# Adaptive-norm block: neighborhood attention with SSD mixer, then gated short convolution

A Trainium2 kernel in Tile, and a series of changes to it. Each change is traced through the code, then its result is given.

The kernel normalises and modulates 256 rows of `x` and 256 of `cx`, projects them by `w_in`, and runs 16 attention heads and 8 SSD groups before `w_out`, a second norm, a gated short convolution and `sc_out`. SP streams weight blocks into `raw` buffers; ACT and DVE split those that `weight` queues into a high and a low F32R part, and PE sums the products of these parts in eight PSUM banks. The work is written as Python generators, and `pump` and `force` choose which one emits next from the times that `Plan` predicts and from conditions on emitted work, such as `got` and `attn`. The lists `free_t`, `free_h`, `free_b` and `free_r` lend out fixed buffers at build time. On the chip, engines and DMA queues are ordered by semaphores generated from each instruction's reads and writes of the same tile.

## The inputs

The reference program's inputs, by name, type and shape:

~~~text
x: float32 [1, 256, 2048]
c: float32 [1, 2048]
ctx: float32 [1, 256, 2048]
c_ctx: float32 [2048]
ada_w: float32 [2, 2048, 6144]
ada_b: float32 [2, 6144]
norm_g: float32 [2, 2048]
na_ssd_w_in: float32 [1, 2048, 14400]
ssd_conv_w: float32 [1, 5, 4096]
ssd_conv_b: float32 [1, 4096]
ssd_a_log: float32 [1, 2, 32]
ssd_dt_bias: float32 [1, 2, 32]
ssd_d: float32 [1, 32]
ssd_norm_g: float32 [1, 2048]
q_norm_g: float32 [1, 128]
k_norm_g: float32 [1, 128]
na_rpb: float32 [1, 16, 15, 31]
na_ssd_w_out: float32 [1, 4096, 2048]
sc_w_in: float32 [1, 2048, 8192]
sc_conv_w: float32 [1, 3, 2048]
sc_w_out: float32 [1, 2048, 2048]
~~~

## The kernel

This version passes the check below. Parts that the changes do not touch are left out, as marked.

~~~python
from collections import defaultdict, deque
from contextlib import ExitStack
import concourse.bass as bass
import concourse.tile as tile
from concourse import mybir
from concourse._compat import with_exitstack
F32 = mybir.dt.float32
F32R = mybir.dt.float32r
AF = mybir.ActivationFunctionType
ALU = mybir.AluOpType
AX = mybir.AxisListType
D = 2048
KB = 16
EPS = 1e-6
COL_Q, COL_G, COL_Z, COL_K, COL_V, COL_X = 0, 2048, 4096, 6144, 8192, 10240
COL_B, COL_C, COL_DT = 12288, 13312, 14336
_off = {}
_n = 0
for _name, _w in (("c", 16), ("cc", 16), ("g0", 16), ("ab0", 48), ("g1", 16), ("ab1", 48), ("cw", 160), ("cb", 32),
                  ("sg", 16), ("qg", 1), ("kg", 1), ("scw", 48), ("dtb", 1), ("alog", 1), ("dcol", 16)):
    _off[_name] = (_n, _n + _w)
    _n += _w
NSMALL, NFIRST = _n, 96
_coff = {}
_n = 0
for _name, _w in (("ident", 128), ("sel", 2), ("mhalf", 32), ("strip", 384), ("mask", 64)):
    _coff[_name] = (_n, _n + _w)
    _n += _w
NCONST, CFIRST = _n, 162
class Plan:
    NAMES = {"PE": "PE", "DVE": "DVE", "Activation": "ACT", "Pool": "POOL", "SP": "SP"}
    RATE = 270.0
    def __init__(self):
        self.t = dict.fromkeys(("PE", "DVE", "ACT", "POOL", "SP"), 0.0)
        self.w, self.r, self.last = defaultdict(float), defaultdict(float), defaultdict(float)
        self.dma = 0.0
        self.pool = (0.0, 0.0)
    def keys(self, ap):
        a, n = ap.ap, ap.tensor.name
        if type(ap.tensor).__name__ == "Tile" and not n.startswith("dram"):
            lo = ap.offset % a[0][0] if a[0][0] else ap.offset
            hi = lo + sum(abs(s) * (c - 1) for s, c in a[1:])
            return [(n, u) for u in range(lo // 128, hi // 128 + 1)]
        if n.startswith("in_") or n.startswith("out_"):
            return []
        hi = ap.offset + sum(abs(s) * (c - 1) for s, c in a)
        return [(n, u) for u in range(ap.offset // 256, hi // 256 + 1)]
    def ready(self, aps):
        return max((self.w[k] for a in aps for k in self.keys(a)), default=0.0)
    @staticmethod
    def size(a):
        n = 1
        for _, c in a.ap[1:]:
            n *= c
        return n
# ... lines 56 to 78 left out
    def psum(aps):
        return any(a.tensor.name.startswith("bank") for a in aps)
    def add(self, b):
        i = b.ins
        e, op = self.NAMES[str(i.engine).split(".")[-1]], i.opcode
        ins = [x.bass_ap for x in i.ins if hasattr(x, "bass_ap")]
        outs = [x.bass_ap for x in i.outs if hasattr(x, "bass_ap")]
        ki, ko = [k for a in ins for k in self.keys(a)], [k for a in outs for k in self.keys(a)]
        s = self.t[e]
        for k in ki:
            s = max(s, self.w[k] + 60)
        for k in ko:
            s = max(s, 0.0 if e == "PE" else self.w[k] + 60, self.r[k] + 60)
        if op == "DMACopy":
            n = 4
            for _, c in outs[0].ap:
                n *= c
            self.t[e] = s + 450
            if e == "SP":
                self.dma = max(self.dma, s + 1000) + n / self.RATE
                done = free = self.dma + 1000
            else:
                done = free = max(self.dma, s + 1000) + n / self.RATE + 2500
        else:
            d, lat = self.cost(e, op, i, ins, outs)
            if e == "DVE" and not self.psum(ins + outs) and self.pool[0] <= s < self.pool[1]:
                s = self.pool[1]
            if e == "POOL":
                self.pool = (s, s + d)
            self.t[e] = s + d
            free, done = s + d, s + d + lat
        for k in ki:
            self.r[k] = max(self.r[k], free)
            self.last[k[0]] = max(self.last[k[0]], free)
        for k in ko:
            self.w[k] = done
            self.last[k[0]] = max(self.last[k[0]], done)
        return b
class Task:
    def __init__(self, gen, tmps=0, halves=0):
        self.gen, self.tmps, self.halves, self.cond, self.on = gen, tmps, halves, None, False
@with_exitstack
def kernel_body(ctx: ExitStack, tc, x, cx, ada0, ada_w, ada_b, w_in, w_out, sc_in, sc_out, rpb, small, const,
                       strict, rows, out):
    nc = tc.nc
    PS = bass.MemoryType.PSUM
    sb = ctx.enter_context(tc.tile_pool(name="sb", bufs=1))
    pj = ctx.enter_context(tc.tile_pool(name="pj", bufs=1, space=PS))
    dr = ctx.enter_context(tc.tile_pool(name="dr", bufs=1, space=bass.MemoryType.DRAM))
    ctx.enter_context(tc.manual_schedule())
    V, S, G, T, DMA = nc.vector, nc.scalar, nc.gpsimd, nc.tensor, nc.sync
    DMA2 = nc.scalar
    plan = Plan()
    E = plan.add
    def st(shape, tag, dt=F32, name=None):
        return sb.tile(list(shape), dt, tag=tag, name=name or tag, bufs=1)
    def drt(shape, name):
        return dr.tile(list(shape), F32, name="dram_" + name)
    NTMP, NHALF, NRAW, NW = 9, 9, 5, 3
    free_t = [st([128, 512], f"tmp{k}") for k in range(NTMP)]
    free_h = [st([128, 256], f"half{k}") for k in range(NHALF)]
    free_b = [pj.tile([128, 512], F32, tag=f"bank{k}", name=f"bank{k}", bufs=1) for k in range(8)]
    free_r = [st([128, 1024], f"raw{k}") for k in range(NRAW)]
    WH = [st([128, 1024], f"wH{k}", F32R) for k in range(NW)]
    WL = [st([128, 1024], f"wL{k}", F32R) for k in range(NW)]
    KT, QT, Vt, gt = st([128, 4, 512], "KT", F32R), st([128, 4, 256], "QT", F32R), st([128, 4, 512], "Vt"), st([128, 4, 256], "gt")
    KL, QL = st([128, 4, 512], "KL", F32R), st([128, 4, 256], "QL", F32R)
    sz, xtm, yi = st([128, 4, 256], "sz"), st([128, 2, 512], "xtm"), st([128, 4, 256], "yi")
    PT = [st([128, 4, 256], f"PT{k}") for k in range(2)]
    spare = [t.rearrange("p a b -> p (a b)") for t in (PT[0], PT[1], xtm, yi)]
    free_r += spare
    spare_names = {t.tensor.name for t in spare}
    def take(pool):
        b = min(pool, key=lambda a: plan.last[a.tensor.name])
        pool[:] = [a for a in pool if a is not b]
        return b
    tmp, half, raw_ = (lambda: take(free_t)), (lambda: take(free_h)), (lambda: take(free_r))
    two = lambda ap: ap.rearrange("p (a b) -> p a b", a=2)
    four = lambda ap: ap.rearrange("p (a b) -> p a b", a=4)
    def mm(o, l, r, start, stop):
        E(T.matmul(o, l, r, start=start, stop=stop, skip_group_check=True))
    def turn(o, i):
        k = i.shape[0]
        E(T.transpose(o, i, ident if k == 128 else ident[:k, :k]))
    urgent, side, back = [], [], []
    got = set()
    HOR = ((urgent, 4500.0), (side, 2500.0), (back, 1500.0))
    budget = [NTMP, NHALF]
    reserve = [0]
    def spawn(q, gen, tmps=0, halves=0):
        q.append(Task(gen, tmps, halves))
    def cap(task, tmps, halves):
        budget[0] += task.tmps - tmps
        budget[1] += task.halves - halves
        task.tmps, task.halves = tmps, halves
# ... lines 174 to 194 left out
    def grow(task):
        _, t, h = task.cond
        if t - task.tmps > budget[0] or h - task.halves > budget[1]:
            return False
        cap(task, t, h)
        return True
# ... lines 201 to 225 left out
    def sweep(q):
        q[:] = [t for t in q if t.cond != "end"]
    hold = [False]
    halfsplit = []
    def pump():
        splits_try()
        again = True
        while again:
            again = False
            for q, hor in HOR[:2] if hold[0] else HOR:
# ... lines 236 to 247 left out
                if again:
                    break
    def force(ok, qs=(urgent, side)):
        pump()
        while not ok():
            best = None
            for q in qs:
                for task in list(q):
                    if not begin(task):
                        continue
                    if task.cond == "end":
                        sweep(q)
                        continue
                    eng, f, nb = task.cond
                    if eng in ("if", "grow"):
                        if not (f() if eng == "if" else f - task.tmps <= budget[0] and nb - task.halves <= budget[1]):
                            continue
                        when_ = 0.0
                    else:
                        if len(free_b) < nb:
                            continue
                        when_ = max(plan.t["ACT" if eng == "AQ" else eng], plan.ready(f))
                    if best is None or when_ < best[0]:
                        best = (when_, q, task)
            if best is None:
                raise RuntimeError("nothing to emit: " + str([(k, t.on, t.cond if t.cond is None else t.cond[0],
                                   t.gen.__name__) for k, q in enumerate((urgent, side, back)) for t in q]) + str(budget)
                                   + str(len(free_b)))
            if best[2].cond[0] == "grow":
                grow(best[2])
            run(best[1], best[2])
            sweep(best[1])
            pump()
    def banks(n):
        force(lambda: len(free_b) >= n)
        return [take(free_b) for _ in range(n)]
    def bank():
        return take(free_b)
    def give(pool, *bs):
        pool.extend(bs)
    W_ = lambda eng, *aps, nb=0: (eng, aps, nb)
    when = lambda f: ("if", f, 0)
    sm = st([128, NSMALL], "small")
    E(DMA2.dma_start(sm[:, :NFIRST], small[:, :NFIRST]))
    cs_ = st([128, NCONST], "const")
    E(DMA2.dma_start(cs_[:, :CFIRST], const[:, :CFIRST]))
    P_ = lambda n: sm[:, _off[n][0]:_off[n][1]]
    C_ = lambda n: cs_[:, _coff[n][0]:_coff[n][1]]
    ident, strip, mask, mhalf = C_("ident"), C_("strip"), C_("mask"), C_("mhalf")
    U, ONES, L = strip[:, 0:128], strip[:, 128:256], strip[:, 256:384]
    loads, wq = deque(), deque()
    pos = dict(load=0, split=0, use=0)
    RAW, HL = {}, {}
    onload = {}
    later = deque()
    started = [False]
    ngem = [0]
    def issue():
        while (loads or later) and (free_r or (loads and callable(loads[0]))):
            if loads and callable(loads[0]):
                loads.popleft()()
                continue
            if later and (not loads or (ngem[0] < loads[0][7] and len(RAW) - ngem[0] >= 5 - loads[0][7])):
                kind, key, w, r0, nb, c0, n = later.popleft()
                ngem[0] += 1
            elif loads:
                kind, key, w, r0, nb, c0, n, _ = loads.popleft()
            else:
                return
            raw = raw_()
            v = raw[:, :nb * n].rearrange("p (b c) -> p b c", b=nb)
            if w is ada0:
                E(DMA.dma_start(raw, ada0[r0]))
            else:
                E(DMA.dma_start(v, w[r0:r0 + nb * 128, c0:c0 + n].rearrange("(b p) c -> p b c", p=128)))
            RAW[key] = (raw, v)
    nw = [0]
    room = [2]
    def weight(w, r0, nb, c0, n):
        loads.append(("w", nw[0], w, r0, nb, c0, n, room[0]))
        nw[0] += 1
    lows = deque()
    def split():
        k = pos["split"]
        raw, v = RAW.pop(k)
        nb, n = v.shape[1], v.shape[2]
        if n == 64:
            while lows:
                low_part()
            W = WH[k % NW].rearrange("p (b c) -> p b c", b=nb)
            E(S.copy(W[:, :, :64], v))
            E(V.tensor_tensor(out=W[:, :, 64:], in0=v, in1=W[:, :, :64].bitcast(F32), op=ALU.subtract))
            HL[k] = (W, None)
            pos["split"] += 1
            give_raw(raw)
            issue()
            return
        H = WH[k % NW][:, :nb * n].rearrange("p (b c) -> p b c", b=nb)
        Lo = WL[k % NW][:, :nb * n].rearrange("p (b c) -> p b c", b=nb)
        E(S.copy(H, v))
        lows.append((k, H, Lo, v, raw))
        pos["split"] += 1
    def low_part():
        k, H, Lo, v, raw = lows.popleft()
        E(V.tensor_tensor(out=Lo, in0=v, in1=H.bitcast(F32), op=ALU.subtract))
        HL[k] = (H, Lo)
        give_raw(raw)
        issue()
    def lows_try():
        while lows and not hold[0] and plan.ready([lows[0][1]]) <= max(plan.t["PE"], plan.t["DVE"]) + 200:
            low_part()
# ... lines 359 to 371 left out
    def splits_try():
        if hold[0]:
            return
        lows_try()
        while pos["split"] < pos["use"] + NW and pos["split"] in RAW:
            if plan.ready([RAW[pos["split"]][1]]) > max(plan.t["PE"], plan.t["ACT"]) + 300:
                return
            split()
            lows_try()
    def use(ahead=0):
        k = pos["use"] + ahead
        while pos["split"] <= k:
# ... lines 384 to 387 left out
            split()
        while k not in HL:
            low_part()
        splits_try()
        return HL.pop(k)
    def used():
        pos["use"] += 1
        splits_try()
    def q_ada(j, *parts):
        for part in range(2):
            if parts and part not in parts:
                continue
            for q in range(4):
                loads.append(("a", ("ada", j, part, q), ada0, 8 * j + 4 * part + q, 4, 0, 256, 2))
    def q_proj(w, c0, nc_, rows=D):
        room[0] = 2 if w is w_in and c0 >= COL_K else 1
        nb = 1024 // nc_
        for r0 in range(0, rows, nb * 128):
            weight(w, r0, nb, c0, nc_)
    def give_raw(raw):
        if not (spare_names and started[0] and raw.tensor.name in spare_names):
            free_r.append(raw)
    def later_loads():
        started[0] = True
        free_r[:] = [a for a in free_r if a.tensor.name not in spare_names]
        for n in range(16):
            lay = 0 if n < 4 else 1
            c0 = 4096 + n * 512 if n < 4 else (n - 4) * 512
            for k in range(8):
                later.append(("g", ("gem", n, k), ada_w[lay], k * 256, 2, c0, 512))
    CK, CV, CQ, CG = (lambda a: COL_K + a * 512), (lambda a: COL_V + a * 512), (lambda a: a * 512), (lambda a: COL_G + a * 512)
    cpad = st([128, KB, 32], "Btm", name="cpad")
# ... lines 420 to 427 left out
    def w_seg(j, *cs):
        for c in cs:
            weight(w_in, j * 256, 2, c(0), 512)
# ... lines 431 to 468 left out
    def rstd(o, s, n, eps, w):
        E(V.tensor_scalar(out=o, in0=s, scalar1=1.0 / n, scalar2=eps, op0=ALU.mult, op1=ALU.add))
        E(G.tensor_tensor(out=o, in0=o, in1=mhalf[:, :w], op=ALU.pow))
    XS = {}
    ssq = st([128, 16], "ssq")
    def x_load(t):
        src = x if t < 2 else cx
        r0 = (t % 2) * 128
        for q in range(4):
            xt = st([128, 512], f"hH{4 * t + q}", name=f"xs{4 * t + q}")
            E(DMA.dma_start(xt, src[r0:r0 + 128, q * 512:(q + 1) * 512]))
            XS[4 * t + q] = xt
# ... lines 481 to 523 left out
    def x_gen(c):
        ts = (2 * c, 2 * c + 1)
        for t in ts:
            yield from x_norm(t)
            if c:
                yield from x_pair(0, (t,))
        for k2 in range(c, KB // 2):
            yield from x_pair(k2, ts)
    hH, hL = [None] * KB, [None] * KB
    def mm_act(ps, actH, actL, H, Lo, first, last):
        for t in range(len(ps)):
            tt = slice(t * 128, (t + 1) * 128)
            o = ps[t][:, :H.shape[-1]]
            mm(o, actH[:, tt], H, first, False)
            mm(o, actH[:, tt], Lo, False, False)
            mm(o, actL[:, tt], H, False, last)
            pump()
# ... lines 541 to 552 left out
    def mm_both(ps, act, H, Lo, first, last):
        for b, o in enumerate(ps):
            bb = slice(b * 128, (b + 1) * 128)
            mm(o, H[:, bb], act, first, False)
            mm(o[:, :256], Lo[:, bb], act[:, :256], False, last)
            if b % 2:
                pump()
    def chunk(kb0, kind, ps, first, last, lhs=None):
        H, Lo = use()
        nb = H.shape[1]
        for j in range(nb):
            kb = kb0 + j
            aH, aL = (hH[kb], hL[kb]) if lhs is None else lhs(kb)
            f, l = first and j == 0, last and j == nb - 1
            if kind == "act":
                mm_act(ps, aH, aL, H[:, j], Lo[:, j], f, l)
            elif kind == "both":
                mm_both(ps, aH, H[:, j], Lo[:, j], f, l)
            else:
                mm_ws(ps, aH, aL, H[:, j], Lo[:, j], kind, f, l)
        used()
# ... lines 574 to 730 left out
    def kv(j, key, t, HLo):
        ps, = banks(1)
        rows_(j, key, t, ps, HLo, True, True)
        spawn(urgent, part_gen(j, key, t, pars[key][t], ps))
    def b_part(j):
        H, Lo = use()
        for k in range(2):
            mm_ws(psB0, hH[2 * j + k], hL[2 * j + k], H[:, k], Lo[:, k], 512, j == 0 and k == 0, j == 7 and k == 1)
        used()
    for j in range(8):
# ... lines 741 to 764 left out
        else:
# ... lines 766 to 773 left out
            b_part(j)
    force(lambda: all(("part", 7, key, t) in got for key in "KV" for t in range(4)), (urgent,))
    got.add(("V", 0))
    cwh = st([128, 160], "cwh")
# ... lines 778 to 784 left out
    rpbs = drt([16, 64, 320], "rpbs")
    E(DMA.dma_start(rpbs, bass.AP(tensor=rpb.tensor, offset=76, ap=[[465, 16], [0, 64], [1, 320]])))
    dcol = P_("dcol")
    for b_ in bias:
        E(G.memset(b_[:, 2, :], 0.0))
    mixd = drt([32, 128, 256], "mixd")
    mH = [None] * 32
    def put_mix(i, o):
        if free_rows[0] > i % 16:
            yield W_("ACT", o)
            hl = st([128, 2, 256], f"hH{i}" if i < 16 else f"hL{i - 16}", F32R, name=f"mix{i}")
            E(S.copy(hl[:, 0], o))
            yield W_("DVE", hl[:, 0])
            E(V.tensor_tensor(out=hl[:, 1], in0=o, in1=hl[:, 0].bitcast(F32), op=ALU.subtract))
            mH[i] = hl
            give(free_h, o)
            return
        yield W_("AQ", o)
        E(DMA2.dma_start(mixd[i], o))
        give(free_h, o)
        written.add(i)
    written = set()
    attn = [0]
    def kq_gen(key, a, ps, nt, stat, dst, low, banked):
# ... lines 809 to 818 left out
        def norm(t):
            kn = kns[t] = tmp()
            E(V.tensor_tensor(out=four(kn), in0=ps[t].rearrange("p (h d) -> p h d", h=4),
                              in1=stat[:, 4 * t:4 * t + 4].unsqueeze(2).to_broadcast([128, 4, 128]), op=ALU.mult))
            if banked:
                give(free_b, ps[t])
# ... lines 825 to 828 left out
        for t in range(nt):
            yield W_("PE", kns[t], nb=1)
            pt = bank()
            for h in range(4):
                turn(pt[:, h * 128:(h + 1) * 128], kns[t][:, h * 128:(h + 1) * 128])
            o = slice(t * 128, (t + 1) * 128)
            yield W_("ACT", pt)
            if key == "K":
                give(free_t, kns[t])
                E(S.copy(dst[:, :, o], four(pt)))
                yield W_("DVE", dst[:, :, o])
                E(V.tensor_tensor(out=low[:, :, o], in0=four(pt), in1=dst[:, :, o].bitcast(F32), op=ALU.subtract))
            else:
                E(S.mul(dst[:, :, o], four(pt), gqk))
                yield W_("DVE", dst[:, :, o])
                E(V.scalar_tensor_tensor(out=low[:, :, o], in0=four(pt), scalar=gqk, in1=dst[:, :, o].bitcast(F32),
                                         op0=ALU.mult, op1=ALU.subtract))
                give(free_t, kns[t])
            give(free_b, pt)
        got.add((key, a))
    def v_gen(a, ps):
        yield when(lambda: not (attn[0] < 8 * a))
        for t in range(4):
            on_dve = a == 3 and t % 2
            yield W_("DVE" if on_dve else "ACT", ps[t])
            E(V.tensor_copy(Vt[:, t, :], ps[t]) if on_dve else S.copy(Vt[:, t, :], ps[t]))
            give(free_b, ps[t])
        got.add(("V", a))
    def silu2_gen(key, a, ps, dst, ok):
        yield when(lambda: ok())
        for b in range(2):
            yield W_("ACT", ps[b])
            th = tmp()
            E(S.activation(th, ps[b], AF.Tanh, scale=0.5))
            yield W_("DVE", th)
            E(V.scalar_tensor_tensor(out=dst[:, 2 * b:2 * b + 2, :].rearrange("p b c -> p (b c)"), in0=th, scalar=1.0,
                                     in1=ps[b], op0=ALU.add, op1=ALU.mult))
            give(free_t, th)
            give(free_b, ps[b])
        got.add((key, a))
    b0 = rpbs[0, :, :]
    PHL, VHL = [], [st([128, 4, 128], f"V{k}", F32R) for k in "HL"]
    s4s = [st([128, 8], f"s4_{k}") for k in range(4)]
    def head_gen(a, h):
        hd = 4 * a + h
        bt, s4 = bias[hd % 2], s4s[hd % 4]
        yield when(lambda: hd < 2 or ("pv", hd - 2) in got)
        yield W_("SP")
        for r in range(4):
            E(DMA.dma_start(bt[64 * (r % 2):64 * (r % 2) + 64, r // 2, :].rearrange("p (a b) -> p a b", a=4),
                            bass.AP(tensor=b0.tensor, offset=b0.offset + hd * 64 * 320 + (7 - r) * 31 - 61,
                                    ap=[[319, 64], [31, 4], [1, 64]])))
        yield W_("DVE", bt)
        bv = bt[:, 0:2, :].rearrange("p q (r c) -> p (q r) c", c=64)
        E(V.tensor_tensor(out=bv, in0=bv, in1=mask.unsqueeze(1).to_broadcast([128, 8, 64]), op=ALU.add))
        sps = {}
        def score(qt):
            ps = bank()
            o = slice(qt * 128, (qt + 1) * 128)
            mm(ps, QT[:, h, o], KT[:, h, :], True, False)
            mm(ps, QT[:, h, o], KL[:, h, :], False, False)
            mm(ps, QL[:, h, o], KT[:, h, :], False, True)
            return ps
        def top(qt, ps):
            sp = sps[qt] = tmp()
            E(V.tensor_tensor_reduce(out=two(sp), in0=two(ps), in1=bt[:, 1:3, :] if qt else bt[:, 0::2, :], scale=1.0,
                                     scalar=-3.0e38, op0=ALU.add, op1=ALU.max, accum_out=s4[:, qt:qt + 1]))
# ... lines 896 to 898 left out
            E(S.activation(sp, sp, AF.Exp, bias=s4[:, 2 + qt:3 + qt], scale=1.0, accum_out=s4[:, 4 + qt:5 + qt]))
        def scale_(qt):
            sp = sps[qt]
            E(V.reciprocal(s4[:, 6 + qt:7 + qt], s4[:, 4 + qt:5 + qt]))
            E(V.tensor_scalar(out=sp, in0=sp, scalar1=s4[:, 6 + qt:7 + qt], scalar2=0.5, op0=ALU.mult, op1=ALU.mult))
        def trans(qt):
            pt = bank()
            for kt in range(4):
                turn(pt[:, kt * 128:(kt + 1) * 128], sps[qt][:, kt * 128:(kt + 1) * 128])
            give(free_t, sps[qt])
            return pt
        yield when(lambda: ("K", a) in got and ("Q", a) in got)
        yield ("grow", 2, 0)
        yield W_("PE", KL[:, h, :], QL[:, h, :], nb=1)
# ... lines 913 to 917 left out
        yield W_("DVE", p1)
        yield from top(1, p1)
        yield W_("DVE", sps[0])
        scale_(0)
        yield W_("DVE", sps[1])
        scale_(1)
        yield when(lambda: hd < 1 or ("pv", hd - 1) in got)
        if not PHL:
            PHL.extend(st([128, 4, 256], f"PT{k}", F32R, name=f"P{'HL'[k]}") for k in range(2))
        PH, PL = PHL
        for qt in range(2):
            o = slice(qt * 128, (qt + 1) * 128)
            yield W_("PE", sps[qt], nb=1)
            pt = trans(qt)
            yield W_("ACT", pt)
            E(S.copy(PH[:, :, o], four(pt)))
            yield W_("DVE", PH[:, :, o])
            E(V.tensor_tensor(out=PL[:, :, o], in0=four(pt), in1=PH[:, :, o].bitcast(F32), op=ALU.subtract))
            give(free_b, pt)
        yield ("cap", 0, 0)
        yield when(lambda: ("V", a) in got and ("G", a) in got)
        yield ("grow", 0, 1)
        yield W_("ACT", Vt)
        VH, VL = VHL
        vh = Vt[:, :, h * 128:(h + 1) * 128]
        E(S.copy(VH, vh))
        yield W_("DVE", VH)
        E(V.tensor_tensor(out=VL, in0=vh, in1=VH.bitcast(F32), op=ALU.subtract))
        yield W_("PE", PL, VL, nb=1)
        po = bank()
        for kt in range(4):
            mm(po[:, :256], VH[:, kt], PH[:, kt, :], kt == 0, False)
            mm(po[:, :256], VH[:, kt], PL[:, kt, :], False, False)
            mm(po[:, :256], VL[:, kt], PH[:, kt, :], False, kt == 3)
        got.add(("pv", hd))
        yield W_("DVE", po)
        o = half()
        E(V.tensor_tensor(out=o, in0=po[:, :256], in1=gt[:, h, :], op=ALU.mult))
        give(free_b, po)
        attn[0] += 2
        yield from put_mix(hd, o)
    dtl, csl, wst, wl = st([128, 2, 64], "dtl"), st([128, 2, 64], "csl"), st([128, 2, 64], "wst"), st([128, 64], "wl")
    ncs, ebc = st([128, 2, 64], "ncs"), st([128, 64], "ebc")
    csr, exr = drt([64, 256], "csr"), drt([64, 256], "exr")
    def dt_gen(ps):
        f, b = slice(0, 32), slice(32, 64)
        per = lambda ap: ap.unsqueeze(1).to_broadcast([128, 4, 64])
        tt, rw = tmp(), half()
        E(DMA.dma_start(rw[:, :128], rows[0].partition_broadcast(128)))
        yield W_("ACT", ps)
        E(S.copy(tt, ps))
        give(free_b, ps)
        yield W_("PE", tt, nb=1)
# ... lines 971 to 1062 left out
    def conv_end(acc_, th, o):
        E(V.scalar_tensor_tensor(out=o, in0=th, scalar=1.0, in1=acc_, op0=ALU.add, op1=ALU.mult))
# ... lines 1065 to 1184 left out
    def group_gen(s, gi):
# ... lines 1186 to 1192 left out
        CB = tmp()
# ... lines 1194 to 1249 left out
        for b in range(2):
# ... lines 1251 to 1257 left out
            E(S.activation(sq, y, AF.Square))
            ys.append(y)
            sqs.append(sq)
        ssd_done[0] += 1
        yield W_("DVE", sqs[1])
        E(V.tensor_tensor(out=sqs[0], in0=sqs[0], in1=sqs[1], op=ALU.add))
        give(free_h, sqs[1])
        yield ("cap", 0, 3)
        yield W_("PE", sqs[0], nb=1)
        pst = bank()
        for t in range(2):
            mm(pst[:, t:t + 1], sqs[0][:, t * 128:(t + 1) * 128], ONES[:, :1], t == 0, True)
        give(free_h, sqs[0])
        yield ("cap", 0, 3)
        yield W_("DVE", pst)
        r2 = r2s[g % 2]
        E(V.tensor_scalar(out=r2, in0=pst[:, 0:2], scalar1=1.0 / 256, scalar2=4 * EPS, op0=ALU.mult, op1=ALU.add))
        give(free_b, pst)
        E(G.tensor_tensor(out=r2, in0=r2, in1=mhalf[:, :2], op=ALU.pow))
        yield W_("PE", r2, nb=1)
        Rb = bank()
        for t in range(2):
            turn(Rb[:, t * 128:(t + 1) * 128], r2[:, t:t + 1].to_broadcast([128, 128]))
        yield W_("DVE", Rb)
        for b in range(2):
            i = 2 * g + b
            o = ys[b]
            E(V.scalar_tensor_tensor(out=o, in0=o, scalar=P_("sg")[:, i:i + 1], in1=Rb[:, :256], op0=ALU.mult, op1=ALU.mult))
        give(free_b, Rb)
        yield ("cap", 0, 2)
        for b in range(2):
# ... lines 1289 to 1291 left out
    spawn(urgent, kq_gen("K", 0, parK, 4, statk, KT, KL, False), 4)
    spawn(urgent, kq_gen("Q", 0, psQ, 2, statq, QT, QL, True), 2)
    def do_g(a, nxt):
        psG = banks(2)
        proj(512, 256, psG, nxt)
        spawn(urgent, silu2_gen("G", a, psG, gt, lambda: attn[0] >= 8 * a and (a or ("K", 0) in got)), 1)
    def do_ssd(s, nxt):
        if s:
            psB = banks(2)
            proj(256, 512, psB, 1)
            spawn(urgent, make_b(s, psB), 3)
        psC, = banks(1)
        proj(256, 256, [psC], 4)
        spawn(urgent, make_c(s, psC), 0, 2)
        psX = banks(4)
        proj(512, 512, psX, 2)
        for gi in range(2):
            spawn(urgent, make_x(s, gi, psX[2 * gi:2 * gi + 2]), 3)
        psZ = banks(2)
        proj(512, 256, psZ, nxt)
        spawn(urgent, silu2_gen("Z", s, psZ, sz, lambda: ssd_done[0] >= 2 * s and ("K", 0) in got), 1)
        for gi in range(2):
            spawn(side, group_gen(s, gi), 4, 4)
# ... lines 1315 to 1319 left out
    for k in range(2):
        W, _ = use()
# ... lines 1322 to 1328 left out
    def do_qk(a, nxt):
        psQ = banks(2)
        proj(512, "act", psQ, 4)
        spawn(urgent, kq_gen("Q", a, psQ, 2, statq, QT, QL, True), 2)
        psK = banks(4)
        proj(512, "act", psK, nxt)
        spawn(urgent, kq_gen("K", a, psK, 4, statk, KT, KL, True), 4)
        for h in range(4):
            spawn(side, head_gen(a, h))
    def do_gv(a, nxt):
        do_g(a, 4)
        psV = banks(4)
        proj(512, "act", psV, nxt, a == 3)
        spawn(urgent, v_gen(a, psV))
    for a in range(1, 3):
        do_qk(a, 2)
        do_gv(a, 2)
        do_ssd(a, 2)
    do_qk(3, 2)
    do_ssd(3, 2)
    def mix_gen(ip):
        pair = (2 * ip, 2 * ip + 1)
        yield when(lambda: all(i in written or mH[i] is not None for i in pair) and free_rows[0] > (2 * ip + 1) % 16)
        pair = [i for i in pair if mH[i] is None]
        if not pair:
            return
        i0, n = pair[0], len(pair)
        yield W_("AQ", mixd[i0:i0 + n])
        mx = tmp()
        m3 = two(mx)
        E(DMA2.dma_start(m3[:, :n], mixd[i0:i0 + n].rearrange("b p c -> p b c")))
        yield W_("ACT", mx)
        for j, i in enumerate(pair):
            hl = st([128, 2, 256], f"hH{i}" if i < 16 else f"hL{i - 16}", F32R, name=f"mix{i}")
            E(S.copy(hl[:, 0], m3[:, j]))
            E(V.tensor_tensor(out=hl[:, 1], in0=m3[:, j], in1=hl[:, 0].bitcast(F32), op=ALU.subtract))
            mH[i] = hl
        give(free_t, mx)
    def mixes(k):
        for ip in order[k::3]:
            yield from mix_gen(ip)
    for k in range(3):
        spawn(urgent, mixes(k), 1)
# ... lines 1372 to 1376 left out
    at = [0]
    def res_gen(k, c0, ps):
        cols = slice(c0, c0 + 512)
        yield when(lambda: n_back[0] >= 3)
        yield W_("SP", mrow[0:1])
        g2 = []
# ... lines 1383 to 1388 left out
        for t in range(2):
            gb, xr = g2[t]
            yield when(lambda: x1 and (k in passed or ("rows", k, t) in got))
            yield W_("DVE", ps[t], gb)
            E(V.tensor_tensor(out=gb, in0=ps[t], in1=gb, op=ALU.mult))
# ... lines 1394 to 1401 left out
            got.add(("sq", k, t))
        done.append(k)
    A1 = st([128, KB], "A1")
    S1 = M1[:, 0]
    r1 = st([128, 2], "r1")
    h1 = {}
    rb1 = []
    late = [None] * 8 + \
        [xtm[:, k // 2, (k % 2) * 256:(k % 2) * 256 + 256] for k in range(4)] + [yi[:, k, :] for k in range(4)]
    held = {}
    def turn_gen():
        yield when(lambda: n_back[0] >= 11.5 and attn[0] == 32 and ssd_done[0] == 8)
        for k in range(2):
            pt = st([128, 4, 256], f"PT{k}", name=f"late{k}")
            late[4 * k:4 * k + 4] = [pt[:, q, :] for q in range(4)]
        E(V.scalar_tensor_tensor(out=A1, in0=M1[:, 1], scalar=1.0, in1=P_("g1"), op0=ALU.add, op1=ALU.mult))
        for kp in range(0, KB, 2):
            yield when(lambda: ("x1", kp // 4) in got and (kp < 8 or len(passed) == 4))
            yield W_("PE", x1[0][:, kp * 128:(kp + 2) * 128], x1[1][:, kp * 128:(kp + 2) * 128], nb=1)
            pt = bank()
            for b in range(2):
                for t in range(2):
                    turn(pt[:, b * 256 + t * 128:b * 256 + (t + 1) * 128], x1[t][:, (kp + b) * 128:(kp + b + 1) * 128])
            if kp == 14:
                keep_up(8)
                yield when(lambda: ("sq", 3, 1) in got)
            for b in range(2):
                kb = kp + b
                if kp < 8 or kp == 14:
                    yield W_("ACT", pt)
                    E(S.activation(late[kb], pt[:, b * 256:(b + 1) * 256], AF.Copy, scale=A1[:, kb:kb + 1]))
                else:
                    held[kb] = pt
                got.add(("turn", kb))
            if kp < 8 or kp == 14:
                give(free_b, pt)
    def keep_up(n):
        pt = bank()
        for _ in range(n):
            turn(pt[:, :128], ident)
        give(free_b, pt)
    s3 = st([128, 2], "s3")
    def norm_gen():
        yield when(lambda: all(("sq", k, 1) in got for k in range(3)))
        yield W_("DVE", ss1)
        E(V.tensor_reduce(out=s3, in_=ss1[:, :, 0:3], axis=AX.X, op=ALU.add))
        E(V.tensor_scalar(out=s3, in0=s3, scalar1=D * EPS, scalar2=None, op0=ALU.add))
        rb = None
        for t in range(2):
            yield when(lambda: ("sq", 3, t) in got)
            yield W_("DVE", ss1[:, t])
            r = r1[:, t:t + 1]
            E(V.tensor_scalar(out=r, in0=ss1[:, t, 3:4], scalar1=s3[:, t:t + 1], scalar2=1.0 / D, op0=ALU.add, op1=ALU.mult))
            E(G.tensor_tensor(out=r, in0=r, in1=mhalf[:, :1], op=ALU.pow))
            ahead = t == 0 and pos["split"] < pos["use"] + NW and pos["split"] in RAW
            if ahead:
                split()
            if ahead:
                while lows:
                    low_part()
            yield W_("PE", r, nb=0 if t else 1)
            if t == 0:
                rb = bank()
            turn(rb[:, t * 128:(t + 1) * 128], r.to_broadcast([128, 128]))
        keep_up(6)
        hls = {}
        def low(kb):
            E(V.scalar_tensor_tensor(out=hls[kb][:, 1], in0=late[kb], scalar=S1[:, kb:kb + 1], in1=hls[kb][:, 0].bitcast(F32),
                                     op0=ALU.add, op1=ALU.subtract))
            hL[kb] = hls[kb][:, 1]
            h1[kb] = hls[kb].rearrange("p a b -> p (a b)")
        base = pos["use"]
        r2 = None
        for kb in range(KB):
            yield when(lambda: ("turn", kb) in got and (kb < 6 or pos["use"] >= base + kb // 2 - 2))
            yield W_("DVE", rb if r2 is None else r2, held[kb] if kb in held else late[kb])
            if kb not in held:
                E(V.tensor_tensor(out=late[kb], in0=late[kb], in1=rb[:, :256] if r2 is None else r2, op=ALU.mult))
            else:
                E(V.scalar_tensor_tensor(out=late[kb], in0=held[kb][:, (kb % 2) * 256:(kb % 2) * 256 + 256], scalar=A1[:, kb:kb + 1],
                                         in1=r2, op0=ALU.mult, op1=ALU.mult))
                if kb % 2:
                    give(free_b, held[kb])
            hls[kb] = st([128, 2, 256], f"hL{kb}", F32R, name=f"h1_{kb}")
            E(S.activation(hls[kb][:, 0], late[kb], AF.Identity, bias=S1[:, kb:kb + 1], scale=1.0))
            if kb:
                low(kb - 1)
# ... lines 1489 to 1498 left out
    NTAIL = 13
# ... lines 1500 to 1553 left out
    def ordered(k, gen):
        yield when(lambda: seq[0] == k)
        yield from gen
        seq[0] += 1
    def both(p, o=None):
        yield W_("ACT", p)
        o = half() if o is None else o
        E(S.copy(o, p[:, 256:]))
        yield W_("DVE", o)
        E(V.tensor_tensor(out=o, in0=p[:, :256], in1=o, op=ALU.add))
        give(free_b, p)
        return o
    def cg_gen(i, ps):
        for b in range(4):
            yield from both(ps[b], cg[:, b, :])
# ... lines 1569 to 1583 left out
    def bg_gen(i, ps):
        for b in range(4):
            bg = yield from both(ps[b])
            yield W_("DVE", bg, v[:, b, :])
            E(V.tensor_tensor(out=v[:, b, :], in0=bg, in1=v[:, b, :], op=ALU.mult))
            give(free_h, bg)
# ... lines 1590 to 1613 left out
    def fin_gen(n, ps):
        cols = slice(n * 512, (n + 1) * 512)
        yield when(lambda: n_back[0] >= 15)
        gb, o = tmp(), tmp()
        yield W_("SP", mrow[3:4])
        E(DMA.dma_start(gb, mrow[3, cols].partition_broadcast(128)))
        for t in range(2):
            if t:
                o = tmp()
            yield W_("DVE", ps[t], gb)
            E(V.tensor_tensor(out=o, in0=ps[t], in1=gb, op=ALU.mult))
            give(free_b, ps[t])
            E(V.tensor_tensor(out=o, in0=o, in1=x1[t][:, cols], op=ALU.add))
            yield W_("SP", o)
            E(DMA.dma_start(out[t * 128:(t + 1) * 128, cols], o))
            give(free_t, o)
        give(free_t, gb)
    for n in range(4):
        if n == 1:
            force(lambda: n_back[0] >= 15, (urgent, back))
        ps = banks(2)
        for kb in range(0, KB, 2):
            force(lambda: y2[kb + 1] is not None)
            chunk(kb, "act", ps, kb == 0, kb == KB - 2, lambda i: (y2[i][:, 0], y2[i][:, 1]))
        spawn(urgent, fin_gen(n, ps), 3)
    force(lambda: not urgent, (urgent,))
_INS = ['x', 'cx', 'ada0', 'ada_w', 'ada_b', 'w_in', 'w_out', 'sc_in', 'sc_out', 'rpb', 'small', 'const', 'strict', 'rows']
def kernel(**inputs):
    import numpy as np
    import concourse.bacc as bacc
    from concourse.bass_utils import run_bass_kernel_spmd
    f = lambda n: np.asarray(inputs[n])
    chan = lambda v: np.asarray(v).reshape(-1, 128).T
    def col(v):
        o = np.zeros((128, 1), np.float32)
        o[:v.size, 0] = v.ravel()
        return o
    small = np.concatenate([
        chan(f('c')), chan(f('c_ctx')), chan(f('norm_g')[0]), chan(f('ada_b')[0]), chan(f('norm_g')[1]), chan(f('ada_b')[1]),
        chan(f('ssd_conv_w')[0]), chan(f('ssd_conv_b')[0]), chan(f('ssd_norm_g')[0]), col(f('q_norm_g')), col(f('k_norm_g')),
        chan(f('sc_conv_w')[0]), col(f('ssd_dt_bias')), col(f('ssd_a_log')),
        chan(np.repeat(f('ssd_d')[0], 64))], axis=1)
    j = np.arange(128)
    qc, kc = j % 64, np.arange(64)
    start = np.clip(qc - 8, 0, 48)
    ok = (kc[None] >= start[:, None]) & (kc[None] < start[:, None] + 16)
    one = lambda m: m.astype(np.float32)
    le, lt = one(j[:, None] <= j[None]), one(j[:, None] < j[None])
    o = np.ones((128, 128), np.float32)
    const = np.concatenate([
        np.eye(128, dtype=np.float32), one((j[:, None] % 32) == np.arange(2)[None]), np.full((128, 32), -0.5, np.float32),
        le, o, le.T, np.where(ok, 0, -1e30).astype(np.float32)], axis=1)
    strict = np.stack([lt.T, lt], axis=1)
    ada0 = np.stack([f('ada_w')[0][q * 512:(q + 1) * 512, b + j * 256:b + j * 256 + 256].reshape(4, 128, 256).transpose(1, 0, 2)
                     for j in range(8) for b in (2048, 0) for q in range(4)]).reshape(64, 128, 1024)
    arr = {
        'x': f('x')[0], 'cx': f('ctx')[0], 'ada0': ada0, 'ada_w': f('ada_w'), 'ada_b': f('ada_b'), 'w_in': f('na_ssd_w_in')[0],
        'w_out': f('na_ssd_w_out')[0], 'sc_in': f('sc_w_in')[0], 'sc_out': f('sc_w_out')[0], 'rpb': f('na_rpb')[0],
        'small': small, 'const': const, 'strict': strict,
        'rows': np.concatenate([f('ssd_dt_bias')[0].reshape(1, 64), f('ssd_a_log')[0].reshape(1, 64)], axis=1)}
    nc = bacc.Bacc("TRN2", target_bir_lowering=False, num_devices=1, dynamic_dma_scratch_size=1024)
    arrays, args = {}, []
    for n in _INS:
        a = np.ascontiguousarray(arr[n])
        arrays[f"in_{n}"] = a
        args.append(nc.dram_tensor(f"in_{n}", a.shape, mybir.dt.from_np(a.dtype), kind="ExternalInput").ap())
    args.append(nc.dram_tensor("out_0", (256, D), F32, kind="ExternalOutput").ap())
    with tile.TileContext(nc) as tc:
        kernel_body(tc, *args)
    r = run_bass_kernel_spmd(nc, [arrays], core_ids=[0])
    return r.results[0]["out_0"].reshape(1, 256, D)
~~~

## The check

Each version is built for the chip and then run in the instruction-level simulator with its race detector on. The run must end, and the outputs must be finite and agree with the reference within bounds. A version can fail by a data race (a PSUM bank conflict among them), a semaphore race, a deadlock, NaN or inf, wrong values, a read of memory that it has not written, or a refusal by the build. The simulator fills memory that was never written with NaN and refuses most reads of bytes that still belong to an earlier tile. Tile gives a tile its slot at its first write; tiles of one tag take their slots in the order in which the code first writes them, while other ready work may be reordered; a deadlock over slots is found when the kernel is built.

## Change 1, to the kernel above

This one passes the check and is taken as given; a later change starts from it.

~~~diff
--- before.py
+++ after.py
@@ -316,10 +316,7 @@
                 return
             raw = raw_()
             v = raw[:, :nb * n].rearrange("p (b c) -> p b c", b=nb)
-            if w is ada0:
-                E(DMA.dma_start(raw, ada0[r0]))
-            else:
-                E(DMA.dma_start(v, w[r0:r0 + nb * 128, c0:c0 + n].rearrange("(b p) c -> p b c", p=128)))
+            E(DMA.dma_start(v, w[r0:r0 + nb * 128, c0:c0 + n].rearrange("(b p) c -> p b c", p=128)))
             RAW[key] = (raw, v)
     nw = [0]
     room = [2]
@@ -394,11 +391,11 @@
         pos["use"] += 1
         splits_try()
     def q_ada(j, *parts):
-        for part in range(2):
+        for part, base in ((0, 2048), (1, 0)):
             if parts and part not in parts:
                 continue
             for q in range(4):
-                loads.append(("a", ("ada", j, part, q), ada0, 8 * j + 4 * part + q, 4, 0, 256, 2))
+                loads.append(("a", ("ada", j, part, q), ada_w[0], q * 512, 4, base + j * 256, 256, 2))
     def q_proj(w, c0, nc_, rows=D):
         room[0] = 2 if w is w_in and c0 >= COL_K else 1
         nb = 1024 // nc_
@@ -849,9 +846,8 @@
     def v_gen(a, ps):
         yield when(lambda: not (attn[0] < 8 * a))
         for t in range(4):
-            on_dve = a == 3 and t % 2
-            yield W_("DVE" if on_dve else "ACT", ps[t])
-            E(V.tensor_copy(Vt[:, t, :], ps[t]) if on_dve else S.copy(Vt[:, t, :], ps[t]))
+            yield W_("ACT", ps[t])
+            E(S.copy(Vt[:, t, :], ps[t]))
             give(free_b, ps[t])
         got.add(("V", a))
     def silu2_gen(key, a, ps, dst, ok):
@@ -1274,10 +1270,15 @@
         E(V.tensor_scalar(out=r2, in0=pst[:, 0:2], scalar1=1.0 / 256, scalar2=4 * EPS, op0=ALU.mult, op1=ALU.add))
         give(free_b, pst)
         E(G.tensor_tensor(out=r2, in0=r2, in1=mhalf[:, :2], op=ALU.pow))
-        yield W_("PE", r2, nb=1)
+        yield W_("DVE", r2)
+        dg = half()
+        for t in range(2):
+            E(V.tensor_scalar(out=dg[:, t * 128:(t + 1) * 128], in0=ident, scalar1=r2[:, t:t + 1], scalar2=None, op0=ALU.mult))
+        yield W_("PE", dg, nb=1)
         Rb = bank()
         for t in range(2):
-            turn(Rb[:, t * 128:(t + 1) * 128], r2[:, t:t + 1].to_broadcast([128, 128]))
+            mm(Rb[:, t * 128:(t + 1) * 128], ONES, dg[:, t * 128:(t + 1) * 128], t == 0, True)
+        give(free_h, dg)
         yield W_("DVE", Rb)
         for b in range(2):
             i = 2 * g + b
@@ -1446,8 +1447,10 @@
         yield W_("DVE", ss1)
         E(V.tensor_reduce(out=s3, in_=ss1[:, :, 0:3], axis=AX.X, op=ALU.add))
         E(V.tensor_scalar(out=s3, in0=s3, scalar1=D * EPS, scalar2=None, op0=ALU.add))
+        dg = half()
         rb = None
         for t in range(2):
+            dt_ = dg[:, t * 128:(t + 1) * 128]
             yield when(lambda: ("sq", 3, t) in got)
             yield W_("DVE", ss1[:, t])
             r = r1[:, t:t + 1]
~~~

## Change 2, on top of change 1

~~~diff
--- before.py
+++ after.py
@@ -118,7 +118,7 @@
     def __init__(self, gen, tmps=0, halves=0):
         self.gen, self.tmps, self.halves, self.cond, self.on = gen, tmps, halves, None, False
 @with_exitstack
-def kernel_body(ctx: ExitStack, tc, x, cx, ada0, ada_w, ada_b, w_in, w_out, sc_in, sc_out, rpb, small, const,
+def kernel_body(ctx: ExitStack, tc, x, cx, ada_w, ada_b, w_in, w_out, sc_in, sc_out, rpb, small, const,
                        strict, rows, out):
     nc = tc.nc
     PS = bass.MemoryType.PSUM
@@ -288,9 +288,9 @@
     W_ = lambda eng, *aps, nb=0: (eng, aps, nb)
     when = lambda f: ("if", f, 0)
     sm = st([128, NSMALL], "small")
-    E(DMA2.dma_start(sm[:, :NFIRST], small[:, :NFIRST]))
+    E(DMA.dma_start(sm[:, :NFIRST], small[:, :NFIRST]))
     cs_ = st([128, NCONST], "const")
-    E(DMA2.dma_start(cs_[:, :CFIRST], const[:, :CFIRST]))
+    E(DMA.dma_start(cs_[:, :CFIRST], const[:, :CFIRST]))
     P_ = lambda n: sm[:, _off[n][0]:_off[n][1]]
     C_ = lambda n: cs_[:, _coff[n][0]:_coff[n][1]]
     ident, strip, mask, mhalf = C_("ident"), C_("strip"), C_("mask"), C_("mhalf")
@@ -1459,14 +1459,17 @@
             ahead = t == 0 and pos["split"] < pos["use"] + NW and pos["split"] in RAW
             if ahead:
                 split()
+            yield W_("DVE", r1[:, t:t + 1])
+            E(V.tensor_scalar(out=dt_, in0=ident, scalar1=r1[:, t:t + 1], scalar2=None, op0=ALU.mult))
             if ahead:
                 while lows:
                     low_part()
-            yield W_("PE", r, nb=0 if t else 1)
+            yield W_("PE", dt_, nb=0 if t else 1)
             if t == 0:
                 rb = bank()
-            turn(rb[:, t * 128:(t + 1) * 128], r.to_broadcast([128, 128]))
+            mm(rb[:, t * 128:(t + 1) * 128], ONES, dt_, t == 0, True)
         keep_up(6)
+        give(free_h, dg)
         hls = {}
         def low(kb):
             E(V.scalar_tensor_tensor(out=hls[kb][:, 1], in0=late[kb], scalar=S1[:, kb:kb + 1], in1=hls[kb][:, 0].bitcast(F32),
@@ -1640,7 +1643,7 @@
             chunk(kb, "act", ps, kb == 0, kb == KB - 2, lambda i: (y2[i][:, 0], y2[i][:, 1]))
         spawn(urgent, fin_gen(n, ps), 3)
     force(lambda: not urgent, (urgent,))
-_INS = ['x', 'cx', 'ada0', 'ada_w', 'ada_b', 'w_in', 'w_out', 'sc_in', 'sc_out', 'rpb', 'small', 'const', 'strict', 'rows']
+_INS = ['x', 'cx', 'ada_w', 'ada_b', 'w_in', 'w_out', 'sc_in', 'sc_out', 'rpb', 'small', 'const', 'strict', 'rows']
 def kernel(**inputs):
     import numpy as np
     import concourse.bacc as bacc
@@ -1667,10 +1670,8 @@
         np.eye(128, dtype=np.float32), one((j[:, None] % 32) == np.arange(2)[None]), np.full((128, 32), -0.5, np.float32),
         le, o, le.T, np.where(ok, 0, -1e30).astype(np.float32)], axis=1)
     strict = np.stack([lt.T, lt], axis=1)
-    ada0 = np.stack([f('ada_w')[0][q * 512:(q + 1) * 512, b + j * 256:b + j * 256 + 256].reshape(4, 128, 256).transpose(1, 0, 2)
-                     for j in range(8) for b in (2048, 0) for q in range(4)]).reshape(64, 128, 1024)
     arr = {
-        'x': f('x')[0], 'cx': f('ctx')[0], 'ada0': ada0, 'ada_w': f('ada_w'), 'ada_b': f('ada_b'), 'w_in': f('na_ssd_w_in')[0],
+        'x': f('x')[0], 'cx': f('ctx')[0], 'ada_w': f('ada_w'), 'ada_b': f('ada_b'), 'w_in': f('na_ssd_w_in')[0],
         'w_out': f('na_ssd_w_out')[0], 'sc_in': f('sc_w_in')[0], 'sc_out': f('sc_w_out')[0], 'rpb': f('na_rpb')[0],
         'small': small, 'const': const, 'strict': strict,
         'rows': np.concatenate([f('ssd_dt_bias')[0].reshape(1, 64), f('ssd_a_log')[0].reshape(1, 64)], axis=1)}
~~~

The change drops the `ada0` input, loads `sm` and `cs_` from SP, and has `norm_gen` broadcast `r1` through a scaled `ident` in `dg` and a `ONES` matmul, returning `dg` afterwards. Two things are to be checked: whether `_INS` and the parameters of `kernel_body` still agree in order, and whether `rb` keeps its `t == 0` half when the second matmul runs without start.

`_INS` now lists 13 names: `x`, `cx`, `ada_w`, `ada_b`, `w_in`, `w_out`, `sc_in`, `sc_out`, `rpb`, `small`, `const`, `strict`, `rows`. `args` is appended in that order, `out_0` comes last, and `kernel_body(tc, *args)` passes them by position. The parameters after `tc` are the same 13 and then `out`. In the version it starts from, `issue` and `q_ada` no longer read `ada0`, so no printed line still reads it.

For each t, Pool's `pow` writes `r`, DVE then scales `ident` by `r1[:, t:t + 1]` into `dt_`, and PE multiplies by `ONES`; each step waits on the one that wrote its operand. Column n of half t becomes r1[n, t] on every partition. The start at `t == 0` clears the bits of the whole bank; the second matmul writes columns 128–255 with clear bits and clears nothing, so columns 0–127 keep their data.

`give(free_h, dg)` follows both matmuls, so the next writer of that half waits for them. `sm` and `cs_` are loaded from SP into the same columns, and their readers wait on the completion semaphore of the load.

Verdict: it passes the check.

Result: the version passed the check.

## Change 3, to the kernel above

~~~diff
--- before.py
+++ after.py
@@ -316,10 +316,7 @@
                 return
             raw = raw_()
             v = raw[:, :nb * n].rearrange("p (b c) -> p b c", b=nb)
-            if w is ada0:
-                E(DMA.dma_start(raw, ada0[r0]))
-            else:
-                E(DMA.dma_start(v, w[r0:r0 + nb * 128, c0:c0 + n].rearrange("(b p) c -> p b c", p=128)))
+            E(DMA.dma_start(v, w[r0:r0 + nb * 128, c0:c0 + n].rearrange("(b p) c -> p b c", p=128)))
             RAW[key] = (raw, v)
     nw = [0]
     room = [2]
@@ -394,11 +391,11 @@
         pos["use"] += 1
         splits_try()
     def q_ada(j, *parts):
-        for part in range(2):
+        for part, base in ((0, 2048), (1, 0)):
             if parts and part not in parts:
                 continue
             for q in range(4):
-                loads.append(("a", ("ada", j, part, q), ada0, 8 * j + 4 * part + q, 4, 0, 256, 2))
+                loads.append(("a", ("ada", j, part, q), ada_w[0], q * 512, 4, base + j * 256, 256, 2))
     def q_proj(w, c0, nc_, rows=D):
         room[0] = 2 if w is w_in and c0 >= COL_K else 1
         nb = 1024 // nc_
~~~

The change loads the layer-0 modulation weights as strided blocks of `ada_w[0]` instead of contiguous blocks of the prepacked `ada0`. Two things are to be checked: whether `q * 512` and `base + j * 256` select for each `j`, part and `q` the block that `ada0` held, and whether the rearranged load fills all of `raw` in the layout that readers of `RAW[key]` expect.

`ada0` is stacked with `j` outermost, then `b in (2048, 0)`, then `q`, so its index is `8 * j + 4 * part + q`, with part 0 at column 2048 and part 1 at column 0. The new loop pairs `(0, 2048), (1, 0)` in the same way. For j = 3, part 1, q = 2 the packed index is 30, which holds rows 1024–1535 and columns 768–1023. The new tuple gives `q * 512` = 1024 and `base + j * 256` = 768, with four row blocks and 256 columns: the same block.

The packing `reshape(4, 128, 256).transpose(1, 0, 2)` puts row 128b + p, column c at position 256b + c of partition p. In `issue`, nb = 4 and n = 256, so `v` covers `raw[:, :1024]`, its full width, and `v[p, b, c]` is that same position. The source `"(b p) c -> p b c"` with p = 128 reads row 128b + p. All 1024 elements per partition are written.

`RAW[key]` holds `(raw, v)` under the unchanged key, so a reader through either view finds the same values and waits on this DMA's completion.

Verdict: it passes the check.

Result: the version passed the check.

## Change 4, on top of change 2

~~~diff
--- before.py
+++ after.py
@@ -1459,8 +1459,6 @@
             ahead = t == 0 and pos["split"] < pos["use"] + NW and pos["split"] in RAW
             if ahead:
                 split()
-            yield W_("DVE", r1[:, t:t + 1])
-            E(V.tensor_scalar(out=dt_, in0=ident, scalar1=r1[:, t:t + 1], scalar2=None, op0=ALU.mult))
             if ahead:
                 while lows:
                     low_part()
~~~

The change removes from `norm_gen` the DVE wait and the `tensor_scalar` that scales `ident` by `r1[:, t:t + 1]` into `dt_`. Two things are to be checked: whether `dt_` holds the diagonal of `r1[:, t:t + 1]` when the `ONES` matmul reads it, and whether the value that the Pool `pow` leaves in `r` reaches `rb` before `late[kb]` is scaled by it.

`dg = half()` lends one of nine [128, 256] buffers, and `dt_` names its two 128-column blocks. The only lines left that name `dt_` are its definition, the planner wait `W_("PE", dt_, nb=0 if t else 1)`, which emits nothing, and `mm(rb[:, t * 128:(t + 1) * 128], ONES, dt_, t == 0, True)`, which reads it. Nobody writes it in `norm_gen`. `take` lends the buffer with the smallest `plan.last`, so untouched halves go out first, and 16 heads take halves before this point. `dg` therefore holds numbers that an earlier task left, and `give` clears nothing. PE forms, for each column n, the sum of 128 such leftovers.

Pool's `pow` still writes `r`, a slice of `r1`, but no printed instruction now reads that result; the removed `tensor_scalar` was the path from `r1` to `rb`.

DVE next multiplies `late[kb]` by `rb[:, :256]`, so both row halves of the second normalisation are scaled by column sums of old data. The values enter `hls`, the gated product `v` and finally `out` through `fin_gen`. Every access is ordered and the numbers are finite, yet the output is wrong.

Verdict: it gives wrong values.

Result: the version gave wrong values.

~~~text
output 0 (1, 256, 2048): relative error 2.780e+08 (under 2e-2 is asked for); farthest at (0, 144, 236): 13794958336.0 for -0.21432146430015564
~~~
